# A change to a kernel

A Trainium2 kernel in raw Bass. Each change is traced through the code before it is run; then its result is given, and at the end why.

## The inputs

From the reference program:

~~~python
D_MODEL = 1024
BATCH = 1
SEQ = 512
DEPTH = 1
PLE_DIM = 256
NSA_HEADS = 8
NSA_GROUPS = 2
NSA_HPG = NSA_HEADS // NSA_GROUPS
HEAD_DIM = 64
CMP_LEN = 32
CMP_STRIDE = 16
CMP_HIDDEN = 256
SEL_LEN = 64
SEL_TOP = 16
WINDOW = 512
Q_BLOCK = 128
FORCE_SCORE = 1e4
CONV_CH = 512
CONV_WIDTH = 31
D_FF = 2816
FFN_CONV_WIDTH = 3
EPS = 1e-6
NEG = -1e30
NSA_Q = NSA_HEADS * HEAD_DIM
NSA_KV = 3 * 2 * NSA_GROUPS * HEAD_DIM
NSA_GATE = 3 * NSA_HEADS
CONV_IN = 2 * CONV_CH
MERGE = 2 * D_MODEL
N_IN = NSA_Q + NSA_KV + NSA_GATE + CONV_IN + MERGE
IN_SPLITS = (NSA_Q, NSA_Q + NSA_KV, NSA_Q + NSA_KV + NSA_GATE, NSA_Q + NSA_KV + NSA_GATE + CONV_IN)
DEPTH_2 = 2
N_MIXERS = 2
N_HEADS = 16
HEAD_DIM_2 = D_MODEL // N_HEADS
CONV_WIDTH_2 = 3
D_FF_2 = 4 * D_MODEL
N_ATTN = (DEPTH_2 + 1) // 2
N_CONV = DEPTH_2 // 2
RMS_EPS = 1e-6
NEG_INF = -1e30
_drawn_inputs = setup_inputs
def setup_inputs(seed=0):
    out = dict(first_inputs(seed))
    for name, value in second_inputs(seed + 1).items():
        if name != "x":
            out[name + "_2"] = value
    return out
def setup_inputs(seed=0):
    import zlib
    import numpy as np
    out = dict(_drawn_inputs(seed))
    spreads = {}
    factors = {'cmp_pos_k': 64.0,
     'cmp_pos_v': 8.0,
     'conv_b': 2.876,
     'conv_ln_b': 5.488,
     'b_conv_out': 3.117,
     'ffn_conv_b': 2.696,
     'g_ple': 5.619}
    for name, (base, spread) in spreads.items():
        noise = np.random.default_rng([zlib.crc32(name.encode()), seed]).standard_normal(out[name].shape)
        drawn = base * np.exp(spread * noise) if base else spread * noise
        out[name] = __import__('jax').numpy.asarray(drawn.astype(out[name].dtype))
    for name, factor in factors.items():
        out[name] = (out[name] * factor).astype(out[name].dtype)
    return out
~~~

## The kernel

This version passes the check below. Parts that the changes do not touch are left out, as marked.

~~~python
import math
from contextlib import ExitStack
import numpy as np
import concourse.bass as bass
from concourse import mybir
P = 128
S = 512
D = 1024
DC = D // P
HD = 64
NEG = -1e30
EPS = 1e-6
# ... lines 13 to 35 left out
def layout_units():
# ... lines 37 to 55 left out
    stage("fox", 24)
# ... lines 57 to 67 left out
def glu_unit(t):
    U = layout_units()
    return U["glu"] + t if t < 4 else U["hidden_k"] + 2 * (t - 4) + 1
def hidden_unit(kv, i):
    return layout_units()[("hidden_k", "hidden_v")[kv]] + 2 * i
def kv_unit(n):
    return layout_units()["hidden_v"] + 2 * n + 1
def merge_unit(m):
    return layout_units()["pairs"] + m + min(m // 4 + 1, 3)
def query_unit(p):
    U = layout_units()
    return U["pairs"] + 5 * (p - 1) if p else U["q0"]
def ffn_order(parts):
    order = [("up", 0)]
    for p in range(1, parts):
        order += [("up", p), ("down", p - 1)]
    return order + [("down", parts - 1)]
def group_sizes():
    U = layout_units()
    sizes = {"cmp_in": 5, "w_out": 2, "ffn_up0": 4, "forget": 4, "fox_out": 2, "mlp1_up0": 5, "conv3": 5, "conv3_out": 3,
             "mlp2_up0": 5}
    return {**{U[stage]: n for stage, n in sizes.items()}, U["ple1"] + 2: 5}
def bank_table():
    U = layout_units()
    bank = {}
    for i in range(4):
        bank[U["cmp_in"] + i] = i
    for t in range(8):
        bank[glu_unit(t)] = (4, 5, 6, 0, 1, 2, 3, 0)[t]
    for n in range(4):
        bank[kv_unit(n)] = (1, 2, 3, 0)[n]
    bank[U["q0"]], bank[U["gates"]] = 2, 0
    for u in range(U["pairs"], U["mix"]):
        bank[u] = u % 2
    for m in range(DC):
        bank[U["mix"] + m] = (0, 1, 4)[m % 3]
    embeds = {U[f"ple{n}"] + i for n in range(3) for i in range(2)}
    at = 4
    for u in range(U["w_out"], U["forget"]):
        if u not in embeds:
            bank[u] = at % ROT
            at += 1
    bank.update(zip(range(U["forget"], U["fox"] + 3), (2, 4, 5, 6)))
    for u in range(U["fox"] + 3, U["fox_out"]):
        bank[u] = u % 2
    bank[U["fox"] + 5] = NB
    at = 0
    for u in range(U["fox_out"], U["end"]):
        if u not in embeds:
            bank[u] = at % ROT
            at += 1
    before, holder = {}, {}
    for u in sorted(bank):
        before[u] = holder.get(bank[u])
        holder[bank[u]] = u
        if U["mix"] <= u < U["w_out"]:
            holder[MIX_CONV[bank[u]]] = u
    return bank, before
MIX_CONV = {0: 2, 1: 3, 4: 5}
EARLY_TAPS = 62
EARLY_IDLE = 8
LN_ADD = ((0, 1), (4, 0), (7, 3))
NSA_FILL = [((2, 2),) * 4] + [((2, 2),) * 4, ((2, 2, 2), (2, 1), (2, 2), (2, 1))] * 4
# ... lines 131 to 137 stand in the diff
    done, passed = {}, 0
    for u in range(layout_units()["end"]):
        done[u] = ("unit_done", u + 1)
    for u0 in sorted(groups):
        for j in range(groups[u0] - 1):
            passed += 1
            done[u0 + j] = ("group_used", passed)
    return done
VEC = {}
_n = 0
for _name, _w in (("g_mix", 8), ("g_ffn", 8), ("g_ple", 8), ("g_final", 8), ("norm2", 96), ("conv_w", CT * CONV_TAPS),
                  ("conv_b", CT), ("ln_g", CT), ("ln_b", CT), ("b_conv_out", 8), ("ffn_w", 3 * 44), ("ffn_b", 44),
                  ("conv3_w", 24), ("b_forget", 1), ("pos_k", 16), ("pos_v", 16)):
    VEC[_name] = _n
    _n += _w
NVEC = _n
def build(nc, x_in, p_in, weights, vectors, last_gain, out):
    U = layout_units()
    GROUPS = group_sizes()
    BANK, BANK_BEFORE = bank_table()
    SLOT_DONE = slot_table(GROUPS)
    with ExitStack() as ctx:
        def sb(name, shape, dt=F32, scope=ctx):
            tile = scope.enter_context(nc.sbuf_tensor(name, shape, dt))
            rest = -(-(-math.prod(shape[1:]) // 8) * 8) % LINE
            if rest:
                scope.enter_context(nc.sbuf_tensor(name + "_rest", [P, rest], F32))
            return tile
        def sem(name):
            return ctx.enter_context(nc.semaphore(name))
        w_raw = sb("w_raw", [P, RAW, UW])
        w_hi = sb("w_hi", [P, RING, UW], F32R)
        w_lo = sb("w_lo", [P, RING, UW], F32R)
        X = sb("resid", [P, DC, S])
        xg_hi = sb("xg_hi", [P, DC, S], F32R)
        xg_lo = sb("xg_lo", [P, DC, S], F32R)
        R = sb("inv_rms", [P, 1, S])
        with ExitStack() as sel:
            prob_s = sb("prob_s", [P, 2, 1280], scope=sel)
        sq = sb("sq", [P, 2, S])
        sq_sum = sb("sq_sum", [P, 1, S])
        T = sb("tile_a", [P, 2, S])
        T2 = sb("tile_b", [P, 2, S])
        vec = sb("vec", [P, NVEC])
        ident = sb("ident", [P, P])
        ident_r = sb("ident_r", [P, P], F32R)
        causal_r = sb("causal_r", [P, P], F32R)
        cmp_mask_r = sb("cmp_mask_r", [P, QB, NCP], F32R)
        valid = sb("valid", [P, QB, 1])
        ones = sb("ones", [P, P])
        ones_r = sb("ones_r", [P, P], F32R)
        mean_col = sb("mean_col", [P, 1])
        mean_ch = sb("mean_ch", [P, P])
        eps_col = sb("eps_col", [P, 1])
        rms_c = sb("rms_c", [P, 2, QB])
        token = sb("token", [P, 14])
        head_sel = sb("head_sel", [P, 8])
        m1 = ExitStack()
        conv_acc = sb("conv_acc", [P, CT, S], scope=m1)
        with ExitStack() as early:
            sb("before_glu", [P, S], scope=early)
            glu = sb("glu", [P, CT, PAD + S], scope=early)
        o_hi = sb("o_hi", [P, 4, S], F32R, m1)
# ... lines 201 to 238 left out
        m1.close()
        M = sb("mixed", [P, DC, S])
        with ExitStack() as ff:
            h_hi = sb("h_hi", [P, 2, 8, S], F32R, ff)
            h_lo = sb("h_lo", [P, 2, 8, S], F32R, ff)
            u4 = sb("u4", [P, 4, S], scope=ff)
            p_raw = sb("p_raw", [P, 2, S], scope=ff)
            p_hi = sb("p_hi", [P, 2, S], F32R, ff)
            p_lo = sb("p_lo", [P, 2, S], F32R, ff)
        with ExitStack() as pl:
            E = sb("ple_e", [P, DC, S], scope=pl)
            G = sb("last_gain", [P, D], scope=pl)
            fin = sb("fin", [P, 20], scope=pl)
        with ExitStack() as fx:
            fq_hi = sb("fq_hi", [P, 2, S], F32R, fx)
            fq_lo = sb("fq_lo", [P, 2, S], F32R, fx)
            fk_hi = sb("fk_hi", [P, 2, S], F32R, fx)
            fk_lo = sb("fk_lo", [P, 2, S], F32R, fx)
            fv = sb("fv", [P, 1, S], scope=fx)
            fv_hi = sb("fv_hi", [P, QB, P], F32R, fx)
            fv_lo = sb("fv_lo", [P, QB, P], F32R, fx)
            fprob = sb("fprob", [P, 2, 1280], scope=fx)
            fstat = sb("fstat", [P, 3, 2, QB], scope=fx)
            fpt_hi = sb("fpt_hi", [P, 2, S], F32R, fx)
            fpt_lo = sb("fpt_lo", [P, 2, S], F32R, fx)
            with ExitStack() as early:
                logf = sb("logf", [P, 4, S], scope=early)
            fo_hi = sb("fo_hi", [P, DC, S], F32R, fx)
            fo_lo = sb("fo_lo", [P, DC, S], F32R, fx)
            c_rows = sb("c_rows", [P, S], scope=fx)
            c_hi = sb("c_hi", [P, S], F32R, fx)
            c_head = sb("c_head", [P, S], F32R, fx)
        with ExitStack() as c3:
            cy_hi = sb("cy_hi", [P, DC, S], F32R, c3)
            cy_lo = sb("cy_lo", [P, DC, S], F32R, c3)
            c3t = sb("c3t", [P, 5, S], scope=c3)
        ps = ctx.enter_context(nc.psum_tensor("ps", [P, 8, S], F32))
        w_loaded = [sem(f"w_loaded{s}") for s in range(RAW)]
        w_hi_ready = sem("w_hi_ready")
        w_ready = sem("w_ready")
        unit_done = sem("unit_done")
        group_used = sem("group_used")
        bank_free = sem("bank_free")
        vec_loaded, p_loaded, out_stored = (sem(n) for n in ("vec_loaded", "p_loaded", "out_stored"))
        x_loaded = [sem(f"x_loaded{c}") for c in range(len(X_PARTS))]
        first_loaded, first_hi, first_ready = sem("first_loaded"), sem("first_hi"), sem("first_ready")
        gain_loaded = sem("gain_loaded")
        c_pool, c_dve, c_act = sem("const_pool"), sem("const_dve"), sem("const_act")
        squared, summed = sem("squared"), sem("summed")
        ssq_done, rms_done, inv_done, bcast_done, r_done = (
            sem(f"norm_{n}") for n in ("ssq", "rms", "inverse", "broadcast", "r"))
        prep_hi, prep_lo = sem("prep_hi"), sem("prep_lo")
        post_t, post_x = sem("post_t"), sem("post_x")
        final_x = sem("final_x")
        def stage_sems(stage, *names):
            return {n: sem(f"{stage}_{n}") for n in names}
        s_glu = stage_sems("glu", "t", "sig", "pad")
        s_cmp = stage_sems("cmp", "dup", "blk", "hi", "lo", "gelu", "turned", "ghi", "glo", "out", "khi", "klo")
        s_kv = stage_sems("kv", "hi", "lo", "turned", "zero")
        s_gate = stage_sems("gate", "sig", "turned", "ready")
        s_mrg = stage_sems("merge", "sig", "conv")
        s_ln = stage_sems("ln", "sum", "mean", "cent", "sq", "acc", "var", "sd", "inv", "bc", "n", "act", "hi", "lo")
        s_mix = stage_sems("mix", "a", "b", "hi", "lo")
# ... lines 302 to 308 stand in the diff
        s_ple = stage_sems("ple", "phi", "plo", "epe", "e", "t", "sig", "g")
        s_c3 = stage_sems("c3", "t", "zz", "z2", "tap", "y", "hi")
        s_fin = stage_sems("last", "z", "sq", "bias", "root", "inv", "turned", "g", "out")
        last_gain_loaded = sem("last_gain_loaded")
        def vcol(name, i, n=1):
            return vec[:, ds(i + VEC[name], n)]
        def norm2_col(layer, which, i):
            return vec[:, ds(i + (VEC["norm2"] + (layer * 6 + which) * DC), 1)]
        def in_two_parts(n):
            return n >= 4 and n % 2 == 0
        def copies(n):
            return n if n <= 3 else (n + 3) // 2
        TURN_BANKS = [BANK[U["ple2"] + 2 + i] for i in (1, 2, 3)] + [NB] + [BANK[U["ple2"] + 6 + i] for i in range(4)]
        block = ctx.enter_context(nc.Block())
        @block.sync
        def _(sp):
            def load(u):
                slot = u % RAW
                if u >= RAW:
                    sp.wait_ge(w_ready, u - RAW + 1)
                sp.dma_start(w_raw[:, slot:slot + 1, :].rearrange("p a n -> p (a n)"),
                             weights[ds(u, 1)].rearrange("a p n -> (a p) n")).then_inc(w_loaded[slot], 16)
            def load_x(c):
                a, b = X_PARTS[c]
                sp.dma_start(X[:, a:b, :], x_in[:, a:b, :]).then_inc(x_loaded[c], 16)
            load_x(0)
            sp.dma_start(w_raw[:, 0, UW // 2:UW], weights[0, :, UW // 2:UW]).then_inc(w_loaded[0], 16)
            load_x(1)
            load(1)
            load_x(2)
            load_x(3)
            load_x(4)
            sp.dma_start(vec[:, DC:NVEC], vectors[:, DC:NVEC]).then_inc(vec_loaded, 16)
            for u in range(2, U["end"]):
                load(u)
                if u == U["ple2"] + 6:
                    sp.wait_ge(unit_done, U["ple2"])
                    sp.dma_start(G[:], last_gain).then_inc(last_gain_loaded, 16)
            for n in range(DC):
                tb, h = divmod(n, 2)
                sp.wait_ge(s_fin["out"], n + 1)
                sp.dma_start(out[:, tb, h * S:(h + 1) * S], M[:, 4 * h + tb, :]).then_inc(out_stored, 16)
            sp.wait_ge(out_stored, 16 * DC)
        @block.gpsimd
        def _(pool):
            pool.memset(ident[:], 0.0).then_inc(c_pool, 1)
            pool.memset(causal[:], 0.0).then_inc(c_pool, 1)
            pool.memset(cmask[:], 0.0).then_inc(c_pool, 1)
            pool.memset(valid[:], 1.0).then_inc(c_pool, 1)
            pool.memset(head_sel[:], 0.0).then_inc(c_pool, 1)
            pool.memset(own[:], 1.0).then_inc(c_pool, 1)
            pool.wait_ge(c_pool, 6)
            pool.affine_select(out=ident[:], in_=ident[:], compare_op=ALU.not_equal, fill=1.0, base=0,
                               pattern=[[-1, P]], channel_multiplier=1).then_inc(c_pool, 1)
            pool.affine_select(out=causal[:], in_=causal[:], compare_op=ALU.is_ge, fill=NEG, base=0,
                               pattern=[[-1, P]], channel_multiplier=1).then_inc(c_pool, 1)
            pool.affine_select(out=cmask[:], in_=cmask[:], compare_op=ALU.is_ge, fill=NEG, base=-31,
                               pattern=[[P, QB], [-16, NCP]], channel_multiplier=1).then_inc(c_pool, 1)
            pool.affine_select(out=valid[:], in_=valid[:], compare_op=ALU.is_ge, fill=0.0, base=-31,
                               pattern=[[P, QB], [0, 1]], channel_multiplier=1).then_inc(c_pool, 1)
            for n, (first, base) in enumerate(((0, 0), (32, 0), (64, -1), (96, -1))):
                rows = head_sel[first:first + 32, :]
                pool.wait_ge(c_pool, 10 + n)
                pool.affine_select(out=rows, in_=rows, compare_op=ALU.not_equal, fill=1.0, base=base,
# ... lines 373 to 418 left out
        def _(pe):
# ... lines 420 to 496 left out
            def norm_spread(n):
                pe.wait_ge(inv_done, n)
                for tb in range(QB):
                    mm = pe.matmul(ps[:, NB, tb * P:(tb + 1) * P], rms_c[:, 1, tb:tb + 1].to_broadcast([P, P]), ident[:],
# ... lines 501 to 577 left out
            def head_scores(A, s, qi, terms):
# ... lines 579 to 581 left out
                qs = slice(qi * P, n)
                for t, (a, b) in enumerate(terms):
                    for hd in range(2):
                        rows = slice(hd * HD, (hd + 1) * HD)
                        pe.matmul(ps[:, 2 + hd, 0:n], a[rows, qs], b[rows, 0:n], start=t == 0, stop=False)
                for hd in range(2):
                    mm = pe.matmul(ps[:, 2 + hd, qs], ident_r[:], causal_r[:], start=False, stop=True)
                mm.then_inc(A["scores"], 1)
# ... lines 590 to 610 left out
            def cmp_scores(p):
# ... lines 612 to 614 left out
                for hd in range(2):
                    pe.matmul(ps[:, 2 + hd, 0:P], ident_r[:], cmp_mask_r[:].rearrange("p a b -> p (a b)"), start=True, stop=False)
                for qi in range(QB):
                    qs = slice(qi * P, (qi + 1) * P)
                    for t, (q, k) in enumerate(((q_hi, kc_hi), (q_hi, kc_lo), (q_lo, kc_hi))):
                        for hd in range(2):
                            rows = slice(hd * HD, (hd + 1) * HD)
                            mm = pe.matmul(ps[:, 2 + hd, qi * NCP:(qi + 1) * NCP], q[rows, p % 2, qs], k[rows, :],
                                           start=False, stop=t == 2 and qi == QB - 1)
                mm.then_inc(s_cs["scores"], 1)
# ... lines 625 to 635 left out
            def scores(j, qi):
# ... lines 637 to 655 left out
            for j in range(9):
                b = j - 1
                for i in range(QB):
                    pieces = NSA_FILL[j][i]
                    if j < 8:
# ... lines 661 to 663 left out
                        scores(j, i)
# ... lines 665 to 693 left out
            for tb in range(QB):
                mm = pe.matmul(ps[:, 3, tb * P:(tb + 1) * P], rms_c[:, 1, tb:tb + 1].to_broadcast([P, P]), ident[:], start=True, stop=True)
# ... lines 696 to 744 left out
                    uu, m, u = U[f"ple{n}"] + t // 4, t % 4, U[f"ple{n}"] + 2 + t % 4
                    if m == 0:
                        weights_here(uu)
                    if t < 4:
                        bank_here(u)
                    else:
                        pe.wait_ge(s_ple["e"], DC * n + t - 4 + 1)
                    for k in range(2):
                        if n < 2:
                            wh, wl = wblock(uu, 2 * m + k)
                            mm = three(ps[:, BANK[u], :], wh, p_hi[:, k, :], wl, p_lo[:, k, :], k == 0, k == 1)
                        else:
                            wh, wl = (w[:, uu % RING, k * S:(k + 1) * S] for w in (w_hi, w_lo))
                            ph, pl_ = (x[:, k, m * P:(m + 1) * P] for x in (p_hi, p_lo))
                            mm = three(ps[:, BANK[u], :], ph, wh, pl_, wl, k == 0, k == 1)
                    if m < 3:
                        mm.then_inc(s_ple["epe"], 1)
                    else:
                        mm.then_inc(unit_done, 1)
            pe.wait_ge(s_ple["plo"], 1)
            embed_tiles(0, 0, 3)
            norm_sums(3)
            embed_tiles(0, 3, 5)
            norm_spread(3)
            embed_tiles(0, 5, DC)
            pe.wait_ge(s_ple["e"], DC)
            pe.wait_ge(prep_lo, DC * 3)
            for u in range(U["ple0"] + 2, U["forget"]):
                unit(u)
            def idle(u0, n):
                for _ in range(n):
                    pe.matmul(ps[:, BANK[u0], :], ident_r[:], ident_r[:].unsqueeze(1).to_broadcast([P, QB, P]), start=True, stop=True)
            def between(n, u0, sums, tiles):
                bank_here(u0)
                idle(u0, sums[0])
                first_sums(n)
                idle(u0, sums[1])
                last_sums(n)
                idle(u0, 2)
                norm_spread(n)
                idle(u0, tiles)
            between(4, U["forget"], (3, 8), 6)
            group_and_norm(U["forget"], 5, 3)
            u0 = U["fox"]
            ahead = FOX_AHEAD
            made = [3 * DC]
            def fill(n):
                for at in range(made[0], made[0] + n):
                    part(u0 + at // DC, at % DC, at % DC + 1)
                made[0] += n
            def fox_here(k):
                pe.wait_ge(A2["olo"], CREDIT + 2 * k + 2)
            def fill_out(k):
                group(U["fox_out"], k, k + 1, fo_hi, fo_lo, fox_here)
            pe.wait_ge(r_done, copies(5))
            fill(ahead)
            def fox_pair(p):
                par = p % 2
                q, k = (fq_hi[:, par, :], fq_lo[:, par, :]), (fk_hi[:, par, :], fk_lo[:, par, :])
                def scores(qi):
                    e, n = 8 * p + 2 * qi, (qi + 1) * P
                    pe.wait_ge(A2["exps"], e + 2)
                    qs = slice(qi * P, n)
# ... lines 808 to 816 stand in the diff
                    for tb in range(QB):
                        mm = pe.transpose(ps[:, 4, tb * P:(tb + 1) * P], fv[:, 0, tb * P:(tb + 1) * P], ident[:])
                    mm.then_inc(A2["vturned"], 1)
                def turn(hd, kb):
                    e = 8 * p + 4 * hd + kb
                    pe.wait_ge(A2["lo"], e + 1)
                    if kb == 0:
                        pe.wait_ge(A2["probs"], CREDIT + 8 * p + 7 + hd)
                    for qi in range(kb, QB):
                        off = P_OFF[qi] + kb * P
                        mm = pe.transpose(ps[:, 4 + kb % 2, qi * P:(qi + 1) * P], fprob[:, hd, off:off + P], ident[:])
                    mm.then_inc(A2["turned"], 1)
                def pv(hd, kb):
                    pe.wait_ge(A2["lo"], 8 * p + 4 * hd + kb + 1 + CREDIT)
                    o = ps[:, 6 + hd, kb * P:S]
                    ph, pl = (t[:, kb % 2, kb * P:S] for t in (fpt_hi, fpt_lo))
                    pe.matmul(o, fv_hi[:, kb, :], ph, start=kb == 0, stop=False)
                    pe.matmul(o, fv_hi[:, kb, :], pl, start=False, stop=False)
                    pe.matmul(o, fv_lo[:, kb, :], ph, start=False, stop=kb == QB - 1).then_inc(A2["pv"], 1)
                def more(i):
                    if p < 7:
                        fill(FOX_FILL[p][i])
                    elif i < DC - 1:
                        fill_out(i)
                pe.wait_ge(bank_free, u0 + 3 * p + 2)
                pe.wait_ge(A2["crow"], p + 1)
                scores(0); more(0)
                scores(1); v_turn(); more(1)
                scores(2); more(2)
                scores(3); more(3)
                pe.wait_ge(A2["vlo"], p + 1)
                pe.wait_ge(A2["olo"], p * 2 + 1)
                turn(0, 0); turn(0, 1); more(4); pv(0, 0); turn(0, 2); more(5); pv(0, 1); turn(0, 3); more(6); pv(0, 2)
                turn(1, 0); pv(0, 3); turn(1, 1); more(7)
                pe.wait_ge(A2["olo"], p * 2 + 2)
                if p == 0:
                    pe.wait_ge(bank_free, u0 + 6)
                pv(1, 0); turn(1, 2); more(8); pv(1, 1); turn(1, 3); more(9); pv(1, 2); more(10); pv(1, 3); more(11)
            for p in range(8):
                fox_pair(p)
            for _ in range(6):
                pe.matmul(ps[:, 2, :], ident_r[:], ident_r[:].unsqueeze(1).to_broadcast([P, QB, P]), start=True, stop=True)
            u0 = U["fox_out"]
            group(u0, DC - 1, DC, fo_hi, fo_lo, fox_here)
            for u in range(u0 + GROUPS[u0], U["mlp1_up0"]):
                unit(u, fo_hi, fo_lo)
            between(6, U["mlp1_up0"], (0, 2), 10)
            def mlp(n, norm_n, prep):
                for kind, p in ffn_order(len(FF2_PARTS)):
                    u0 = U[f"mlp{n}_{kind}{p}"]
                    if kind == "up" and p == 0:
                        group_and_norm(u0, norm_n, prep)
                        for u in range(u0 + GROUPS[u0], u0 + DC):
                            unit(u)
                    elif kind == "up":
                        for u in range(u0, u0 + DC):
                            unit(u)
                    else:
                        hidden0 = U[f"mlp{n}_up{p}"]
                        def hidden_here(k, hidden0=hidden0):
                            pe.wait_ge(bank_free, hidden0 + k + 1)
                        for u in range(u0, u0 + DC):
# ... lines 879 to 946 left out
        def _(dve):
# ... lines 948 to 974 left out
            for n, key in enumerate(("exps", "lo", "olo", "probs")):
                dve.memset(token[:, n + 1:n + 2], 0.0).then_inc(A2[key], CREDIT)
            dve.memset(token[:, 9:10], 0.0).then_inc(s_mrg["sig"], CREDIT)
            dve.wait_ge(c_dve, 1)
            for t in (vv_hi, vv_lo):
                for hd in range(2):
                    other = t[:, hd, :, :, (1 - hd) * HD:(2 - hd) * HD].rearrange("p a b c -> p (a b) c")
                    dve.tensor_scalar(other, ones[:, 0:HD].unsqueeze(1).to_broadcast([P, 2 * QB, HD]), 0.0, None,
# ... lines 983 to 1014 left out
            def blocks(kv, pos):
                for g in range(2):
                    src = kv_dup[:, 2 * kv + g, :].rearrange("p (c s) -> p s c", s=16)
                    for half in range(2):
                        o = blk[:, kv, 8 * half:8 * half + 8, g * NC1:(g + 1) * NC1]
                        at = VEC[pos] + 8 * half
                        dve.tensor_tensor(o, src[:, 0:16:2, half:half + NC1],
                                          vec[:, at:at + 8].unsqueeze(2).to_broadcast([P, 8, NC1]), ALU.add).then_inc(s_cmp["blk"], 1)
# ... lines 1023 to 1035 left out
                low(kk_lo[:, j, :], T[:, j, :], kk_hi[:, j, :], s_kv["lo"])
            def values_low(j):
                dve.wait_ge(s_kv["hi"], 4 + 2 * j)
                for hd in range(2):
                    cols = slice(hd * HD, (hd + 1) * HD)
                    low(vv_lo[:, hd, j, :, cols], ps[:, 3, :].rearrange("p (a b) -> p a b", b=P)[:, :, cols],
                        vv_hi[:, hd, j, :, cols], s_kv["lo"])
            dve.wait_ge(s_glu["pad"], 1)
            for j in range(4):
                uu = U["cmp_in"] + j
                dve.wait_ge(unit_done, uu + 1)
                dve.tensor_tensor(kv_dup[0:HD, j, :], ps[0:HD, BANK[uu], :], R[0:HD, 0, :], ALU.mult).then_inc(s_cmp["dup"], 1)
                dve.tensor_tensor(kv_dup[HD:P, j, 0:S - 1], ps[HD:P, BANK[uu], 1:S], R[HD:P, 0, 1:S], ALU.mult).then_inc(bank_free, 1)
            dve.memset(kc_f[:], 0.0).then_inc(s_cmp["out"], 1)
            dve.wait_ge(s_cmp["dup"], 4)
            dve.wait_ge(bank_free, U["cmp_in"] + 4)
            blocks(0, "pos_k")
            glu_tile(0)
            blocks(1, "pos_v")
            block_low(0)
            dve.wait_ge(bank_free, glu_unit(1) + 1)
            taps(2)
            block_low(1)
            glu_tile(1)
            taps(14)
            glu_tile(2)
            taps(14)
            dve.wait_ge(bank_free, glu_unit(5) + 1)
            glu_tile(3)
            taps(4)
            keys(0)
            hidden_low(0)
            taps(6)
            keys(1)
            taps(8)
            dve.wait_ge(bank_free, kv_unit(1) + 1)
            kv_scaled(2, T2[:, 0:1, :])
            taps(8)
            kv_scaled(3, T2[:, 1:2, :])
            hidden_low(1)
            def query_scaled(p):
                u = query_unit(p)
                scaled(u, bank(u), A1["q"])
            def query_low(p):
                dve.wait_ge(A1["qhi"], p + 1)
                dve.scalar_tensor_tensor(q_lo[:, p % 2:p % 2 + 1, :], bank(query_unit(p)), HD ** -0.5,
                                         q_hi[:, p % 2:p % 2 + 1, :].bitcast(F32), ALU.mult, ALU.subtract).then_inc(bank_free, 1)
            values_low(0)
            taps(EARLY_TAPS - 56)
            query_scaled(0)
            query_low(0)
            values_low(1)
            dve.wait_ge(unit_done, U["cmp_out"] + 1)
            dve.wait_ge(s_cmp["out"], 1)
            dve.tensor_copy(kc_f[0:HD, 0:NC1], ps[0:HD, 4, 0:NC1]).then_inc(s_cmp["out"], 1)
            dve.tensor_copy(kc_f[HD:P, 0:NC1], ps[HD:P, 4, NC1:2 * NC1]).then_inc(s_cmp["out"], 1)
            dve.tensor_tensor(vc_f[:], ps[0:2 * NC1, 5, 0:P], own[:], ALU.mult).then_inc(s_cmp["out"], 1)
            dve.memset(token[:, 12:13], 0.0).then_inc(bank_free, 1)
            dve.wait_ge(s_cmp["khi"], 2)
            dve.wait_ge(s_cmp["out"], 4)
            low(kc_lo[:], kc_f[:], kc_hi[:], s_cmp["klo"])
            low(vc_lo[:], vc_f[:], vc_hi[:], s_cmp["klo"])
# ... lines 1098 to 1104 stand in the diff
                dve.wait_ge(A["probs"], i + CREDIT)
                dve.reciprocal(st[:, 2, par, qi:qi + 1], st[:, 1, par, qi:qi + 1]).then_inc(A["inv"], 1)
                dve.wait_ge(A["inv"], i + 1)
                row = pr[:, P_OFF[qi]:P_OFF[qi] + (qi + 1) * P]
                dve.tensor_scalar(row, row, st[:, 2, par, qi:qi + 1], gate, ALU.mult,
                                  ALU.bypass if gate is None else ALU.mult).then_inc(A["probs"], 1)
            def split_turned(A, e, b, pt, kb):
                dve.wait_ge(A["hi"], e + 1)
                low(pt[1][:, b, kb * P:S], ps[:, 4 + b, kb * P:S], pt[0][:, b, kb * P:S], A["lo"])
            def head_peaks(A, s, qi, st):
                dve.wait_ge(A["scores"], s + 1)
                dve.tensor_reduce(st[:, 0, :, qi:qi + 1], ps[:, 2:4, 0:(qi + 1) * P], AX.X, ALU.max, negate=True).then_inc(A["peak"], 1)
            def head_normalise(A, s, qi, st, probs, gate=None):
                dve.wait_ge(A["exps"], 2 * s + 2)
                dve.reciprocal(st[:, 2, :, qi:qi + 1], st[:, 1, :, qi:qi + 1]).then_inc(A["inv"], 1)
                dve.wait_ge(A["inv"], s + 1)
                for hd in range(2):
                    row = probs[:, hd, P_OFF[qi]:P_OFF[qi] + (qi + 1) * P]
                    dve.tensor_scalar(row, row, st[:, 2, hd, qi:qi + 1], None if gate is None else gate(hd), ALU.mult,
                                      ALU.bypass if gate is None else ALU.mult).then_inc(A["probs"], 1)
            def head_low(A, y, kb):
                dve.wait_ge(A["hi"], y + 1)
                low(pt_lo[:, :, kb * P:S], ps[:, 4:6, kb * P:S], pt_hi[:, :, kb * P:S], A["lo"])
            counted = [0, None]
            def nsa_evict(n):
                if counted[1] is not None:
                    query_low(counted[1])
                    counted[1] = None
                while counted[0] < n // DC:
                    at = counted[0]
                    counted[0] += 1
                    if at < 15 and at % 5 == 0:
                        query_scaled(at // 5 + 1)
                        counted[1] = at // 5 + 1
                    else:
                        m = at - min(at // 5 + 1, 3)
                        scaled(merge_unit(m), merge[:, m:m + 1, :])
            prob_heads = [prob_c[:, n].rearrange("p a h b -> p h a b") for n in range(2)]
            def cmp_peak(p):
                sc = ps[:, 2:4, 0:P].rearrange("p h (a b) -> p h a b", b=NCP)[:, :, :, 0:NC1]
                dve.wait_ge(s_cs["scores"], p + 1)
                if p > 1:
                    dve.wait_ge(A1["turned"], 9 * p - 13)
                dve.tensor_reduce(c_stat[:, 0], sc, AX.X, ALU.max).then_inc(s_cs["stat"], 1)
                dve.wait_ge(s_cs["stat"], 5 * p + 1)
                dve.tensor_tensor(prob_heads[p % 2], sc, c_stat[:, 0].unsqueeze(3).to_broadcast([P, 2, QB, NC1]),
                                  ALU.subtract).then_inc(s_cs["sub"], 1)
            def cmp_normalise(p):
                dve.wait_ge(s_cs["exp"], p + 1)
                dve.tensor_reduce(c_stat[:, 1], prob_heads[p % 2], AX.X, ALU.add).then_inc(s_cs["stat"], 1)
                dve.wait_ge(s_cs["stat"], 5 * p + 2)
                dve.reciprocal(c_stat[:, 2], c_stat[:, 1]).then_inc(s_cs["stat"], 1)
                dve.wait_ge(s_cs["stat"], 5 * p + 3)
                dve.tensor_tensor(c_stat[:, 2], c_stat[:, 2], gates[:, :, p:p + 5:4].rearrange("p a h -> p h a"),
                                  ALU.mult).then_inc(s_cs["stat"], 1)
                dve.wait_ge(s_cs["stat"], 5 * p + 4)
                dve.tensor_tensor(c_stat[:, 3], c_stat[:, 2], valid[:].rearrange("p a b -> p b a").to_broadcast([P, 2, QB]),
                                  ALU.mult).then_inc(s_cs["stat"], 1)
                dve.wait_ge(s_cs["stat"], 5 * p + 5)
                dve.tensor_tensor(prob_heads[p % 2], prob_heads[p % 2], c_stat[:, 3].unsqueeze(3).to_broadcast([P, 2, QB, NC1]),
                                  ALU.mult).then_inc(s_cs["probs"], 1)
            def cmp_low(p):
# ... lines 1167 to 1333 left out
            norm_inverse(4)
            dve.wait_ge(bcast_done, 4)
            def final(m):
                dve.scalar_tensor_tensor(X[:, m:m + 1, :], X[:, m:m + 1, :], vcol("g_final", m), ps[:, NB:NB + 1, :],
                                         ALU.mult, ALU.mult).then_inc(final_x, 1)
            final(0)
            for m in range(1, DC):
                final(m)
                prep_low(3, m - 1, norm2_col(0, 0, m - 1))
            prep_low(3, DC - 1, norm2_col(0, 0, DC - 1))
            norm_inverse(5)
            dve.wait_ge(r_done, copies(5))
            u0 = U["fox"]
            def fox_scaled(n):
                if n % 3 < 2:
                    scaled(u0 + n, bank(u0 + n), A2["qk"])
                else:
                    scaled(u0 + n, fv[:])
            def fox_low(n):
                p, which, par = n // 3, n % 3, n // 3 % 2
                if which == 0:
                    dve.wait_ge(A2["qkhi"], 2 * p + 1)
                    dve.scalar_tensor_tensor(fq_lo[:, par:par + 1, :], bank(u0 + n), HD ** -0.5, fq_hi[:, par:par + 1, :].bitcast(F32),
                                             ALU.mult, ALU.subtract).then_inc(bank_free, 1)
                elif which == 1:
                    dve.wait_ge(A2["qkhi"], 2 * p + 2)
                    low(fk_lo[:, par:par + 1, :], bank(u0 + n), fk_hi[:, par:par + 1, :], bank_free)
            uu = U["forget"]
            dve.wait_ge(unit_done, uu + 1)
            f0, f1, f2, f3 = (logf[:, n, :] for n in range(4))
            dve.tensor_tensor(f0, ps[:, BANK[uu], :], R[:, 0, :], ALU.mult).then_inc(bank_free, 1)
            fox_scaled(0)
            fox_scaled(1)
            dve.memset(f3, 1.0).then_inc(s_fg["dve"], 1)
            dve.wait_ge(bank_free, uu + 1)
            dve.tensor_scalar(f1, f0, vec[:, VEC["b_forget"]:VEC["b_forget"] + 1], 0.0, ALU.add, ALU.min).then_inc(s_fg["dve"], 1)
            fox_low(0)
            fox_low(1)
            fox_scaled(2)
            dve.wait_ge(s_fg["act"], 3)
            dve.wait_ge(s_fg["dve"], 2)
            dve.tensor_tensor(f0, f2, f1, ALU.subtract).then_inc(s_fg["dve"], 1)
            dve.wait_ge(s_fg["dve"], 3)
            dve.tensor_tensor_scan(c_rows[:], f3, f0, 0.0, ALU.mult, ALU.add).then_inc(s_fg["dve"], 1)
            dve.wait_ge(s_fg["act"], 4)
            dve.wait_ge(s_fg["dve"], 4)
            for first in (32, 96):
                rows = slice(first, first + 32)
                low(c_rows[rows, :], c_rows[rows, :], c_hi[rows, :], s_fg["dve"])
            dve.wait_ge(s_fg["dve"], 6)
            dve.tensor_scalar(c_head[:], c_rows[:], head_sel[:, 0:1], None, ALU.mult).then_inc(A2["crow"], 1)
            counted = [3, 3]
            def fox_evict(p, i):
                if p == 7:
                    return
                while counted[1] < counted[0]:
                    fox_low(counted[1])
                    counted[1] += 1
                ended = 5 if (p, i) == (0, 0) else fox_made(p, i) // DC
                while counted[0] < ended:
                    fox_scaled(counted[0])
                    counted[0] += 1
# ... lines 1396 to 1401 stand in the diff
                    for hd in range(2):
                        e = e0 + 2 * qi + hd
                        normalise(A2, e, e, hd, fstat, fprob[:, hd, :], qi)
                def lo(hd, kb):
                    split_turned(A2, e0 + 4 * hd + kb, kb % 2, (fpt_hi, fpt_lo), kb)
                def out_low(p, hd):
                    rows = slice(hd * HD, (hd + 1) * HD)
                    dve.wait_ge(A2["ohi"], 2 * p + hd + 1)
                    low(fo_lo[rows, p:p + 1, :], ps[rows, 6 + hd:7 + hd, :], fo_hi[rows, p:p + 1, :], A2["olo"])
                def evict(i):
                    fox_evict(p, i)
                mx(0)
                if p:
                    fox_evict(p - 1, 11)
                    out_low(p - 1, 1)
                nrm(0)
                mx(1); evict(0); nrm(1)
                dve.wait_ge(A2["vhi"], p + 1)
                low(fv_lo[:], ps[:, 4, :].rearrange("p (a b) -> p a b", b=P), fv_hi[:], A2["vlo"])
                mx(2); evict(1); nrm(2)
                mx(3); evict(2); nrm(3)
                evict(3)
                lo(0, 0); lo(0, 1); evict(4); lo(0, 2); evict(5); lo(0, 3); evict(6); lo(1, 0); out_low(p, 0); lo(1, 1); evict(7)
                lo(1, 2); evict(8); lo(1, 3); evict(9); evict(10)
                if p == 7:
                    out_low(7, 1)
            while counted[0] < 5:
                fox_scaled(counted[0])
                counted[0] += 1
            while counted[1] < counted[0]:
                fox_low(counted[1])
                counted[1] += 1
            for p in range(8):
                fox_pair(p)
            def branch_out(u0, n):
                for m in range(DC):
                    dve.wait_ge(unit_done, u0 + m + 1)
                    dve.wait_ge(squared, DC * (n - 1) + m + 1)
                    if m:
                        add_square(n, m)
                    copy_to(M, m, u0 + m)
            def post(k, n, layer, which, after, prep=None):
                norm_inverse(n)
                dve.wait_ge(bcast_done, n)
                def branch(m):
                    dve.scalar_tensor_tensor(after[m % 2], M[:, m:m + 1, :], norm2_col(layer, which, m), ps[:, NB:NB + 1, :],
                                             ALU.mult, ALU.mult).then_inc(post_t, 1)
                def add(m):
                    dve.wait_ge(post_t, DC * k + m + 1)
                    dve.tensor_tensor(X[:, m:m + 1, :], X[:, m:m + 1, :], after[m % 2], ALU.add).then_inc(post_x, 1)
                for m in range(DC):
                    branch(m)
                    if prep is not None and m > 1:
                        prep_low(prep[0], m - 2, norm2_col(prep[1], prep[2], m - 2))
                    add(m)
                if prep is not None:
                    for m in (DC - 2, DC - 1):
                        prep_low(prep[0], m, norm2_col(prep[1], prep[2], m))
                    norm_inverse(n + 1)
                    if n + 1 < 15:
                        dve.wait_ge(r_done, copies(n + 1))
            def two_banks(u0):
# ... lines 1464 to 1545 left out
        def _(act):
# ... lines 1547 to 1600 left out
            act.activation(ident_r[:], ident[:], ACT.Copy).then_inc(c_act, 1)
            act.activation(causal_r[:], causal[:], ACT.Copy).then_inc(c_act, 1)
# ... lines 1603 to 1851 left out
            u0 = U["fox"]
            def fox_high(n):
                p, which, par = n // 3, n % 3, n // 3 % 2
                highs(u0 + n + 1 + RING)
                if which < 2:
                    act.wait_ge(A2["qk"], 2 * p + which + 1)
                    copy_hi((fq_hi, fk_hi)[which][:, par:par + 1, :], bank(u0 + n), A2["qkhi"], (HD ** -0.5, 1.0)[which])
# ... lines 1859 to 1877 left out
            def fox_pair(p):
                e0 = p * 8
                def ex(qi):
                    for hd in range(2):
                        exps(A2, e0 + 2 * qi + hd, hd, fstat, fprob[:, hd, :], qi, 2 + hd)
                def hi(hd, kb):
                    turned_hi(A2, e0 + (4 * hd + kb), kb % 2, fpt_hi, kb)
                def out_hi(hd):
                    rows = slice(hd * HD, (hd + 1) * HD)
                    act.wait_ge(A2["pv"], e0 + 4 * (hd + 1))
                    copy_hi(fo_hi[rows, p:p + 1, :], ps[rows, 6 + hd:7 + hd, :], A2["ohi"])
# ... lines 1889 to 1891 left out
                act.wait_ge(A2["vturned"], p + 1)
                copy_hi(fv_hi[:], ps[:, 4, :].rearrange("p (a b) -> p a b", b=P), A2["vhi"])
                ex(2); evict(1); ex(3)
                if p < 7:
                    act.activation(c_head[:], c_rows[:], ACT.Copy, scale=head_sel[:, p + 1:p + 2]).then_inc(A2["crow"], 1)
# ... lines 1897 to 1992 left out
def _pack(w, rows=None, cols=None):
# ... lines 1994 to 1998 left out
def _weights(a):
# ... lines 2000 to 2040 left out
    add("fox", inter(_pack(w[:, :D]), _pack(w[:, D:2 * D]), _pack(w[:, 2 * D:3 * D])))
# ... lines 2042 to 2098 left out
~~~

## The check

Each version is built for the chip and then run in the instruction-level simulator with its race detector on. The run must end, and the outputs must be finite and agree with the reference within bounds. A version can fail by a data race, a semaphore race, a deadlock, NaN or inf, wrong values, a read of memory that it has not written, or a refusal by the build. The simulator fills memory that was never written with NaN and refuses most reads of bytes that still belong to an earlier tile.

## Change 1, to the kernel above

~~~diff
--- before.py
+++ after.py
@@ -131,7 +131,7 @@
 def nsa_made(j, i):
     return sum(sum(map(sum, phase)) for phase in NSA_FILL[:j]) + sum(map(sum, NSA_FILL[j][:i + 1]))
 FOX_AHEAD = 24
-FOX_FILL = [(2, 2, 3, 4, 2, 1, 1, 2, 1, 1, 1, 1)] * 6 + [(2, 2, 2, 3, 2, 1, 1, 1, 1, 1, 1, 1)]
+FOX_FILL = [(2, 3, 3, 4, 2, 1, 1, 1, 1, 1, 1, 1)] * 6 + [(2, 3, 2, 3, 2, 1, 1, 1, 1, 1, 1, 0)]
 def fox_made(p, i):
     return 3 * DC + FOX_AHEAD + sum(map(sum, FOX_FILL[:p])) + sum(FOX_FILL[p][:i + 1])
 def slot_table(groups):
@@ -302,7 +302,7 @@
         att_names = ("scores", "peak", "exps", "inv", "probs", "turned", "hi", "lo", "pv", "ohi", "olo")
         A1 = stage_sems("nsa", *att_names, "q", "qhi")
         s_cs = stage_sems("cmp_att", "scores", "sub", "exp", "stat", "probs")
-        A2 = stage_sems("fox", *att_names, "qk", "qkhi", "vturned", "vhi", "vlo", "crow")
+        A2 = stage_sems("fox", *att_names, "masked", "qk", "qkhi", "vturned", "vhi", "vlo", "crow")
         s_fg = stage_sems("forget", "dve", "act")
         s_ffn = stage_sems("ffn", "tap", "conv", "t2", "gelu", "h", "hhi", "t")
         s_mlp = stage_sems("mlp", "t", "r", "s", "hi")
@@ -808,9 +808,8 @@
                     for t, (a, b) in enumerate(((q[0][:, qs], k[0]), (q[0][:, qs], k[1]), (q[1][:, qs], k[0]), (ones_r, c_head))):
                         for hd in range(2):
                             rows = slice(hd * HD, (hd + 1) * HD)
-                            pe.matmul(ps[:, 2 + hd, 0:n], a[rows, :], b[rows, 0:n], start=t == 0, stop=False)
-                    for hd in range(2):
-                        pe.matmul(ps[:, 2 + hd, qs], ident_r[:], causal_r[:], start=False, stop=True).then_inc(A2["scores"], 1)
+                            mm = pe.matmul(ps[:, 2 + hd, 0:n], a[rows, :], b[rows, 0:n], start=t == 0, stop=t == 3)
+                    mm.then_inc(A2["scores"], 1)
                 def v_turn():
                     pe.wait_ge(bank_free, u0 + 3 * p + 3)
                     pe.wait_ge(A2["lo"], CREDIT + 8 * p)
@@ -1098,7 +1097,6 @@
             dve.wait_ge(s_kv["lo"], 2)
             scaled(U["gates"], T[:, 0:1, :])
             def peak(A, e, par, st, qi, b):
-                dve.wait_ge(A["scores"], e + 1)
                 dve.tensor_reduce(st[:, 0, par, qi:qi + 1], ps[:, b, 0:(qi + 1) * P], AX.X, ALU.max, negate=True).then_inc(A["peak"], 1)
             def normalise(A, e, i, par, st, pr, qi, gate=None):
                 dve.wait_ge(A["exps"], e + 1 + CREDIT)
@@ -1396,6 +1394,11 @@
             def fox_pair(p):
                 e0 = 8 * p
                 def mx(qi):
+                    diagonal, step = ps[:, 2:4, qi * P:(qi + 1) * P], 4 * p + qi
+                    dve.wait_ge(A2["scores"], step + 1)
+                    dve.tensor_tensor(diagonal, diagonal, causal_r[:].bitcast(F32).unsqueeze(1).to_broadcast([P, 2, P]),
+                                      ALU.add).then_inc(A2["masked"], 1)
+                    dve.wait_ge(A2["masked"], step + 1)
                     for hd in range(2):
                         peak(A2, e0 + 2 * qi + hd, hd, fstat, qi, 2 + hd)
                 def nrm(qi):
~~~

### Trace

1. The diff, in order.
 - `FOX_FILL`: two row shapes change. This moves which `more(i)` issues a part of units u0+3..u0+23, through `fill`, `fox_made` and `fox_evict`.
 - `stage_sems("fox", ...)`: new semaphore `masked`.
 - PE fox `scores`: the two mask matmuls (`ident_r`, `causal_r`) go. `stop` moves to t == 3, and there is one increment of `A2["scores"]` per step instead of two. Banks 2 and 3.
 - `peak`: loses `wait_ge(A["scores"], e + 1)`.
 - DVE `mx`: waits scores, adds `causal_r` to the diagonal of banks 2 and 3 in place, increments `masked` and waits on it.

2. Totals of the fill. `made` starts at 24 and `fill(24)` brings it to 48. The old row sums to 21, and so does the new one (2+3+3+4+2 = 14, plus seven ones). The last row sums to 18 both ways: 2+3+2+3+2+1+1+1+1+1+1+0. 48 + 126 + 18 = 192 = 24 units of 8 parts. `fill(0)` in pair 6 is an empty range. Nothing is left unissued.

3. Running sums within a row. Old: 2,4,7,11,13,14,15,17,18,19,20,21. New: 2,5,8,12,14,15,16,17,18,19,20,21. Unit ends inside pair p fall at c = 8k - 21p: p=0: 8, 16; p=1: 3, 11, 19; p=2: 6, 14; p=3: 1, 9, 17; p=4: 4, 12, 20; p=5: 7, 15. Pair 6 has 2, 10, 18, with new sums 2,5,7,10,12,13,14,15,16,17,18,18.

4. Does an earlier end overwrite a q buffer still in use? Pair 0 now ends unit 6 (q of pair 2, `par` 0) at `more(2)`, before `scores(3)` of pair 0 reads `fq_hi[:, 0]`; before the change it ended at `more(3)`. On DVE, fox_made(0,2) = 56 gives ended = 7, so `fox_scaled(6)` runs in `evict(2)`. The line is `mx(3); evict(2); nrm(3)`: `mx(3)` has waited `A2["scores"]` >= 4, which is raised by the last matmul of `scores(3)`. ACT's `fox_high(6)` waits `A2["qk"]` >= 5, which that `fox_scaled` raises. The write to `fq_hi[:, 0]` is therefore behind PE's last read of it, and `fox_low(6)` comes later still. Unit 7 (k, par 0) ends at c=16, long after. For p=1, unit 9 ends at c=11, i=3 in both versions. Closed by the wait in `mx(3)`.

5. Is single-buffered `fv` overwritten early? The v unit 3p+5 ends at c = 3p. For p=0 the `(0, 0)` special case holds it back to `evict(1)`. For p=1, c=3 is reached at i=1 in both versions, and i=0 still gives 2. `evict(1)` follows `dve.wait_ge(A2["vhi"], p + 1)`, and ACT raised `vhi` after `vturned`. For p=4, unit 17 ends at i=3; for p=6, unit 23 ends at i=10 instead of 11. Both come after that wait.

6. Can an earlier start deadlock on its bank? Unit n needs unit n-2's bank, apart from unit 5 in NB. Starts that move:
 - p=1: unit 10 at `more(3)` needs unit 8, a v unit finished at i=1 and handled in `evict(1)`, after `mx(2)`. That needs only `scores(2)`, already issued.
 - p=2: unit 13 at i=5 needs unit 11, finished at i=2.
 - p=4: unit 17 at i=1 needs unit 15, finished in pair 3 at i=7 and lowered in `evict(8)`.
 - p=5: unit 20 at i=2 needs unit 18, finished in pair 4 at i=10 and lowered in `fox_evict(4, 11)`, before `nrm(0)`. That needs ACT's high copy and nothing later on PE.
 - p=6: unit 23 at i=4 needs unit 21, finished at i=0.
 - p=0: unit 7 at i=3 needs unit 3, lowered before the pairs.
 No cycle appears. ACT's own evict lines are partly left out; its printed `ex(2); evict(1); ex(3)` sees no unit end moved to i=1.

7. Score counts. PE raises `scores` once per step, so step 4p+qi leaves 4p+qi+1. `mx` waits `step + 1`: first 1, pair 3 qi 2 gives 15, last 32 of 32. The printed fox readers of `A2["scores"]` are `mx` and formerly `peak`. NSA's `head_peaks` keeps its own wait on A1, and the printed calls of `peak` are only those in `mx`.

8. Does one increment cover both banks? The last matmul is hd=1, on rows 64–127 into bank 3, while bank 2's was issued just before it on another row tile. The Trainium skill (TensorE page) states that matmuls complete in program order across tiles and that an increment on the last is sound. The two row tiles write different banks, so there is no row-tile collision. The start at t=0 covers 0:n of each bank and the rest accumulate, so no `first_mm` clears another group.

9. Bank conflict on the in-place add? DVE touches banks 2 and 3 together. PE's `scores(qi+1)` waits `A2["exps"]` at its e+2. The credit lines (`normalise` with `+ CREDIT`, the two-deep `lo` wait in `turn`) fit a credit of 2, so both exps of the previous step are done before PE rewrites the banks. The `scores` wait carries that order to DVE, so no ACT read of these banks overlaps the add. ACT's exps follow `peak`, which follows `masked`. While DVE peaks bank 3, ACT may read bank 2, another bank. The body of `exps` is left out.

10. Is the operand legal and written? `tensor_tensor` takes one PSUM input, one SBUF input and an fp32 PSUM output; the PSUM page of the Trainium skill allows one PSUM tensor input and 4-byte writes. Shapes are [P,2,128] on all three. `causal_r` was written by `act.activation(causal_r[:], ...)`, and PE read it in the NSA `head_scores` that DVE later waited on, so the write is ordered. `bitcast(F32)` reads the same bytes.

11. Same-engine hazard: `peak` reads what the add wrote. `dve.wait_ge(A2["masked"], step + 1)` stands between them, and only this engine increments `masked`, once per step. This closes.

12. Values: the mask was added once over the diagonal block with -1e30 above it; now the same number is added once, and the column range below the diagonal stays untouched. `causal_r` has rows as queries and columns as keys, the same orientation as `ident_r.T @ causal_r`. Results match.

13. `c_head` is rewritten by ACT after `ex(3)`. `ex(3)` follows peaks, which follow `scores(3)` complete with its t=3 read of `c_head`. Order kept.

14. Forecast: no fault was found. The riskiest new access is the two-bank in-place add, closed by `dve.wait_ge(A2["scores"], step + 1)` together with PE's `exps` wait. Next is the earlier end of unit 6, closed by `mx(3)` standing before `evict(2)`. The remaining doubt lies in left-out ACT lines.

Verdict before the run: it passes the check (chance of passing: 88 in 100).

### Result

The version passed the check. It also gave the right result on a Trainium2 chip.

## Why change 1 passed

A near version failed with a data race:

~~~text
RaceCondition: Single-core race (core 0)
WRITE(fv) without proper synchronization with prior op READ(fv) which is PE instruction #4377, but this WRITE is only synchronized with PE instructions through #4376.
Prior Instruction I-6588 :  PE Matmult wait:S[fox_lo]>=10 out=[dt.float32@ps_set+2048:[[4096, 128], [1, 128]]] in=[dt.float32@ident_set:[[128, 128], [1, 128]], dt.float32@fv_set:[[512, 128], [1, 128]]] start_tensor_calc=True stop_tensor_calc=True is_transpose=True tile_size=(128, 128) tile_position=(0, 0) 
[cut]
~~~

From that version to this one:

~~~diff
--- before.py
+++ after.py
@@ -132,5 +132,5 @@
     return sum(sum(map(sum, phase)) for phase in NSA_FILL[:j]) + sum(map(sum, NSA_FILL[j][:i + 1]))
 FOX_AHEAD = 24
-FOX_FILL = [(3, 2, 3, 4, 2, 1, 1, 1, 1, 1, 1, 1)] * 6 + [(3, 2, 2, 3, 2, 1, 1, 1, 1, 1, 1, 0)]
+FOX_FILL = [(2, 3, 3, 4, 2, 1, 1, 1, 1, 1, 1, 1)] * 6 + [(2, 3, 2, 3, 2, 1, 1, 1, 1, 1, 1, 0)]
 def fox_made(p, i):
     return 3 * DC + FOX_AHEAD + sum(map(sum, FOX_FILL[:p])) + sum(FOX_FILL[p][:i + 1])
~~~

The place most likely to break is the single-buffered `fv`. PE reads it in `v_turn()`, issued after `scores(1)`. DVE rewrites it in `fox_scaled(n)` once `fox_made(p, i) // DC` counts the next v unit as finished. In pair 1, unit 8 ends when the row's running sum reaches 3 (48 + 21 + 3 = 72 = 9 × 8).

With the new row `(2, 3, ...)` the sums are 2, 5, so unit 8 is handled in `evict(1)`. That follows `dve.wait_ge(A2["vhi"], p + 1)`; ACT raises `vhi` after waiting for `vturned`, so the four transposes are complete.

The near version began with 3. Its unit 8 ended at i = 0, and `evict(0)` wrote `fv` after only `mx(1)`, whose scores wait covers `scores(1)` and not the `v_turn()` behind it. The message names that pair: a PE transpose reading `fv`, waiting `fox_lo` >= 10, which is `CREDIT + 8 * p` for p = 1 with a credit of 2. DVE was synchronized only through #4376, and the read is #4377. The rule comes from the code and the message: a rewrite by another engine needs a wait that covers the last read.

The mask rewrite holds too: `dve.wait_ge(A2["scores"], step + 1)` precedes the add, and the wait on `masked` precedes the peaks.

The trace in hindsight. The forecast was right. Step 5 decided it: it found c = 3 at i = 1 in pair 1 and closed it with the `vhi` wait.

Step 6 is false in its list "Starts that move", which includes "unit 23 at i=4". Unit 23 starts after sum 10; the old row (9, then 11) and the new row (10, then 12) both start it at i = 4. Its "unit 7 at i=3" in pair 0 has not moved either: it starts after sum 8, and the old row (7, then 11) and the new row (8, then 12) both start it at i = 3. Step 1 also reaches too far with "units u0+3..u0+23": `fill(ahead)` issues units u0+3 to u0+5 before the pairs, so `FOX_FILL` moves parts of u0+6 to u0+23 only. The list in step 6 also omits unit 21 in pair 5, which starts after sum 15: i = 7 before, i = 6 now. It needs unit 19, finished at i = 2, so it is harmless.

Steps 6 and 9 rested partly on left-out ACT lines. The credit of 2, inferred in step 9, is confirmed by the near version's message. The pass and the chip run settle the doubt about ACT for this version.

To carry over. When a fill schedule for a software pipeline is shifted, recompute for each single-buffered tile the step at which its next producer unit ends, and check that the rewrite stands after a wait covering the last reader, not merely the matmuls issued before that reader.
